# A change to a kernel

A Trainium2 kernel in raw Bass. Each change is traced through the code before it is run; then its result is given, and at the end why.

## The inputs

From the reference program:

~~~python
D_MODEL = 2048
BATCH = 1
SEQ = 256
DEPTH = 1
CHUNK = 64
HEAD_DIM = 128
SWA_Q_HEADS = 8
SWA_KV_HEADS = 2
WINDOW = 128
WINDOW_CHUNKS = WINDOW // CHUNK
SB_HEADS = 8
SB_BLOCK = 128
DN_HEADS = 8
DN_CONV = 4
SWA_Q_W = SWA_Q_HEADS * HEAD_DIM
SWA_KV_W = SWA_KV_HEADS * HEAD_DIM
SB_W = SB_HEADS * HEAD_DIM
DN_W = DN_HEADS * HEAD_DIM
IN_WIDTHS = (SWA_Q_W, SWA_KV_W, SWA_KV_W,
             SB_W, SB_W, SB_W,
             3 * DN_W, DN_HEADS, DN_HEADS, DN_W,
             D_MODEL, D_MODEL, D_MODEL)
N_IN = sum(IN_WIDTHS)
N_GROUPS = 4
EXPERTS_PER_GROUP = 8
N_EXPERTS = N_GROUPS * EXPERTS_PER_GROUP
TOP_K = 2
D_EXPERT = 512
MOE_BLOCK = 128
PLE_DIM = 256
kernel_name = "hybrid_swa_stickbreak_gdn_hiermoe"
~~~

The reference program's inputs, by name, type and shape:

~~~text
x: float32 [1, 256, 2048]
p: float32 [1, 1, 256, 256]
mix_norm: float32 [1, 2048]
w_in: float32 [1, 2048, 14864]
swa_q_norm: float32 [1, 128]
swa_k_norm: float32 [1, 128]
swa_sinks: float32 [1, 8]
sb_q_norm: float32 [1, 128]
sb_k_norm: float32 [1, 128]
dn_conv: float32 [1, 4, 3072]
dn_a_log: float32 [1, 8]
dn_dt_bias: float32 [1, 8]
dn_out_norm: float32 [1, 128]
w_branch_a: float32 [1, 1024, 2048]
w_branch_b: float32 [1, 1024, 2048]
w_branch_c: float32 [1, 1024, 2048]
w_out: float32 [1, 2048, 2048]
ffn_norm: float32 [1, 2048]
w_group: float32 [1, 2048, 4]
b_group: float32 [1, 4]
w_router: float32 [1, 2048, 32]
b_router: float32 [1, 32]
w_e_gate: float32 [1, 32, 2048, 512]
w_e_up: float32 [1, 32, 2048, 512]
w_e_down: float32 [1, 32, 512, 2048]
ple_norm: float32 [1, 2048]
w_ple_gate: float32 [1, 2048, 2048]
w_ple_proj: float32 [1, 256, 2048]
~~~

## The kernel

This version passes the check below. Parts that the changes do not touch are left out, as marked.

~~~python
import concourse.bass as bass
from concourse import mybir
from contextlib import ExitStack
F32 = mybir.dt.float32
F32R = mybir.dt.float32r
I32 = mybir.dt.int32
ALU = mybir.AluOpType
ACT = mybir.ActivationFunctionType
AX = mybir.AxisListType
ds = bass.ds
P = 128
D = 2048
KT = D // P
S = 256
TT = S // P
CH = 64
NCH = S // CH
NH = 8
SWQ, SWK, SWV = 0, 1024, 1280
SBQ, SBK, SBV = 1536, 2560, 3584
DNQ, DNK, DNV, DNAB, DNZ = 4608, 5632, 6656, 7680, 7696
GATE = 8720
N_IN = GATE + 3 * D
NE, NG, EPG = 32, 4, 8
DE = 512
WIN = 32
NSLOT = 2 * S
PLE = 256
HS = P ** -0.5
EPS = 1e-6
BIG = 1e30
F_NGC, F_BETA, F_BEG, F_KD, F_SINK, F_CONV = 0, 2, 4, 6, 8, 9
NF = 21
SMALL = 20
EXP_LN_SET = 6
PAIRS, PRO = 4, 4
NG_U, NU = 72, 88
def gate_units(i):
    return range(4) if i == 0 else range(6 * i - 2, 6 * i + 2)
def branch_units(i):
    return range(6 * i + 8, 6 * i + 10) if i < 11 else range(70, 72)
def out_units(n):
    return range(NG_U + 4 * n, NG_U + 4 * n + 4)
FIRST = 17
TRANSPOSE_AT = (26, 44, 62, 73)
PL_PIECE = (0, 1, 3, 4)
CHUNK_BANK = (0, 1, 2, 3, 4, 5, 0, 1)
ACC_BANK = (6, 4, 2, 0)
CHUNK_ORDER = (0, 1, 4, 5, 2, 3, 6, 7)
def hybrid_trunk(nc, x, p, mix_norm, w_in, swa_q_norm, swa_k_norm, swa_sinks, sb_q_norm, sb_k_norm, dn_conv,
                 dn_a_log, dn_dt_bias, dn_out_norm, w_branch_a, w_branch_b, w_branch_c, w_out, ffn_norm, w_group,
                 b_group, w_router, b_router, w_e_gate, w_e_up, w_e_down, ple_norm, w_ple_gate, w_ple_proj, out):
    ctx = ExitStack()
    with ctx:
        def sb(name, shape, dt=F32):
            return ctx.enter_context(nc.sbuf_tensor(name, shape, dt))
        sems = {}
        base = {name: (group, i) for group, names in (
            ("pool_step", ("ab_zero", "iota", "ident", "consts")),
            ("pe_step", ("ksw_ss", "rows_bc", "abT", "vT", "ab_tok", "gc", "lT_mm", "logits", "pT_mm", "counts", "places", "slots")),
            ("act_step", ("x_rms0", "x_rms", "ksw_sq", "ksw_rt", "v_raw", "abT_sb", "vt_sw", "ab_sp", "gc_exp", "x1_rms", "gexps")),
            ("dve_step", ("eps", "rb", "kT_sw", "ab_v", "g", "gc_sb", "maxes", "chosen", "pT", "windows",
                          "jobs"))) for i, name in enumerate(names)}
        base.update(x3T_in=("xnT_in", 8))
        for b in range(PAIRS):
            base[f"ufull{b}"] = (f"full{b}", 16 * (1 + 2 * NH))
        base["u_hi"], base["u_lo"] = ("w_hi", PRO + 8 * NH), ("v_lo", 4 * NH + 2)
        for b in PL_PIECE:
            base[f"plfull{b}"] = (f"mfull{b}", 16 * (NE // 2 if b < 2 else NE))
        def sem(name):
            name = base.get(name, (name, 0))[0]
            if name not in sems:
                sems[name] = ctx.enter_context(nc.semaphore(name))
            return sems[name]
        def event(name, n):
            name, before = base.get(name, (name, 0))
            return sem(name), n + before
        ring_at = -(-nc.sbuf_base // 32) * 32
        ring = sb("ring", [P, 24576])
# ... lines 80 to 92 left out
        def tmp(n):
            for a in arenas:
                if a[1] + n <= a[2]:
                    a[1] += n
                    return a[0][:, a[1] - n:a[1]]
            raise MemoryError(n)
        cv, ex = tmp(768), tmp(768)
# ... lines 100 to 102 left out
        za, sp = tmp(384), tmp(384)
# ... lines 104 to 165 left out
        unit_slot = [ring[:, 2048 * i:2048 * i + 2048].rearrange("p (t n) -> p t n", t=4) for i in range(PAIRS)]
# ... lines 167 to 176 left out
        uh, ul = ([w[:].rearrange("p t n -> p (t n)").rearrange("p (k n) -> p k n", k=4) for w in ws] for ws in (wh, wl))
# ... lines 178 to 183 left out
        m_flat = [ring[:, 4096 * i:4096 * i + 4096].rearrange("p (a n) -> p a n", a=1) for i in range(6)]
        m_flat += [xnT[:, :, :].rearrange("p t s -> p (t s)").rearrange("p (a n) -> p a n", a=1),
                   mo[:, 4096:8192].rearrange("p (a n) -> p a n", a=1),
                   up_odd[:].rearrange("p (a n) -> p a n", a=1)]
        m_gu = [m_flat[i][:, 0, :].rearrange("p (t n) -> p t n", t=8) for i in range(9)]
        m_down = [ring[:, 4096 * i:4096 * i + 4096].rearrange("p (a t n) -> p a t n", a=1, t=2) for i in (4, 5)]
        NPL = 8
# ... lines 191 to 194 left out
        bank = [ctx.enter_context(nc.psum_tensor(f"bank{i}", [P, 512], F32)) for i in range(8)]
        BLOCKS = (slice(0, CH), slice(CH, P))
# ... lines 197 to 204 left out
        w_out_v = w_out.rearrange("a (t p) n -> p (a t) n", p=P)
        weg_v = w_e_gate.rearrange("a e (p t) n -> p (a e) (t n)", p=P)
        weu_v = w_e_up.rearrange("a e (p t) n -> p (a e) (t n)", p=P)
        wed_v = w_e_down.rearrange("a e (t p) n -> p (a e) t n", p=P)
        wpg_v = w_ple_gate.rearrange("a (t p) n -> p (a t) n", p=P)
        wpp_v = w_ple_proj.rearrange("a (t p) n -> p (a t) n", p=P)
        out_v = out.rearrange("a (t p) n -> p (a t) n", p=P)
        def tile_cols(s, h):
            return (DNQ, DNK, DNV, SBV, SBQ, SBK, DNZ, SWQ)[s] + h * P
        ctx.enter_context(nc.allow_non_contiguous_dma(reason="small parameters by partition"))
        block = ctx.enter_context(nc.Block())
        @block.sync
        def _(sp):
# ... lines 218 to 236 left out
            small += [(convw[:, :, j:j + 1], dn_conv[:, j, :].rearrange("a (c p) -> p c a", p=P)) for j in range(4)]
            for i, (to, of) in enumerate(small):
                sp.dma_start(to, of).then_inc(sem("small_in"), 16)
            assert len(small) == SMALL
            for s in range(8):
                sp.wait_ge(*event("tile_mm", s + 1))
                sp.dma_start(slot[s % PAIRS], w_in_v[:, :, ds(tile_cols(s, 0), P)]).then_inc(sem(f"full{s % PAIRS}"), 16)
            with sp.Fori(1, NH) as h:
                for s in range(8):
                    sp.wait_ge(*event("tile_mm", 8 * h + s + 1))
                    sp.dma_start(slot[s % PAIRS], w_in_v[:, :, ds(tile_cols(s, 1) + (h - 1) * P, P)])\
                        .then_inc(sem(f"full{s % PAIRS}"), 16)
            def unit_load(u):
                if u < PAIRS:
                    sp.wait_ge(*event("tile_mm", 8 * NH + u + 1))
                else:
                    sp.wait_ge(*event("unit_mm", u - PAIRS + 1))
                if u >= NG_U:
                    n, k = (u - NG_U) // 4, 4 * ((u - NG_U) % 4)
                    of = w_out_v[:, k:k + 4, 512 * n:512 * n + 512]
                else:
                    for i in range(12):
                        n, b = i // 3, i % 3
                        if u in gate_units(i):
                            k = 4 * (u - gate_units(i)[0])
                            of = w_in_v[:, k:k + 4, GATE + b * D + 512 * n:GATE + b * D + 512 * n + 512]
                        if u in branch_units(i):
                            k = 4 * (u - branch_units(i)[0])
                            of = w_br_v[b][:, k:k + 4, 512 * n:512 * n + 512]
                sp.dma_start(unit_slot[u % PAIRS], of).then_inc(sem(f"ufull{u % PAIRS}"), 16)
            def expert_piece(i, e, odd=0):
                if isinstance(e, int) and e == 0 and i < 2:
                    return sp.dma_start(m_flat[i], weu_v[:, ds(e, 1), i * 4096:i * 4096 + 4096])
                if isinstance(e, int) and e == 0 and i < 4:
                    return sp.dma_start(m_flat[i], weg_v[:, ds(e, 1), (i - 2) * 4096:(i - 2) * 4096 + 4096])
                if i < 2:
                    return sp.dma_start(m_flat[i + 6 * odd], weg_v[:, ds(e, 1), i * 4096:i * 4096 + 4096])
                if i < 4:
                    return sp.dma_start(m_flat[i + 6 * odd if i == 2 else i], weu_v[:, ds(e, 1), (i - 2) * 4096:(i - 2) * 4096 + 4096])
                return sp.dma_start(m_down[i - 4], wed_v[:, ds(e, 1), 2 * (i - 4):2 * (i - 4) + 2, :])
            for u in range(NU):
                unit_load(u)
                if u == 60:
                    expert_piece(2, 1, 1).then_inc(sem("mfull8"), 16)
                if u == 74:
                    for j in range(TT):
                        sp.dma_start(pin[:, j, :], p.rearrange("l a (t p) n -> p (l a t) n", p=P)[:, j, :])\
                            .then_inc(sem("p_in"), 16)
                    sp.wait_ge(*event("unit_mm", gate_units(11)[3] + 1))
                    sp.dma_start(x_tok[:], x.rearrange("a (t p) n -> p (a t) n", p=P)).then_inc(sem("x_in"), 16)
                if u in (78, 80):
                    i = 4 + (u - 78) // 2
                    sp.wait_ge(*event("mT_lo", 8))
                    expert_piece(i, 0).then_inc(sem(f"mfull{i}"), 16)
                if u in (82, 84):
                    i = (u - 82) // 2
                    sp.wait_ge(*event("unit_mm", NG_U))
                    expert_piece(i, 1, 1).then_inc(sem(f"mfull{i + 6}"), 16)
            for i in (0, 2, 1, 3):
                sp.wait_ge(*event("unit_mm", NU - 2 + 2 * (i % 2)))
                expert_piece(i, 0).then_inc(sem(f"mfull{i}"), 16)
            sp.dma_start(wpp, wpp_v).then_inc(sem("wpp_in"), 16)
            sp.wait_ge(*event("jobs", 1))
            def blocks_before(e):
                return sp.value_load(jobs[0:1, 1, ds(e, 1)], min_val=1, max_val=64)
            def later_pieces(h, odd, skip_up=False):
                e = 2 * h + odd
                first = isinstance(h, int) and h == 0
                if not first:
                    before = blocks_before(e - 1)
                    for i in range(3):
                        if skip_up and i == 2:
                            continue
                        sp.wait_ge(*event(f"mused{i}", before))
# ... lines 311 to 340 left out
        def _(pool):
            sel_ = pool.affine_select
            pool.iota(ioi, pattern=[[1, NSLOT + WIN]], base=0, channel_multiplier=0)
            pool.memset(r_dn, 0.0).then_inc(sem("ab_zero"), 1)
            pool.memset(ident[:], 0.0)
# ... lines 346 to 352 left out
            pool.tensor_copy(iota[:], ioi).then_inc(sem("iota"), 1)
            sel_(out=ident[:], in_=ident[:], compare_op=ALU.not_equal, fill=1.0, base=0, pattern=[[-1, P]],
                 channel_multiplier=1).then_inc(sem("ident"), 1)
            sel_(out=negL[:], in_=nones[:], compare_op=ALU.is_ge, fill=0.0, base=0, pattern=[[-1, P]], channel_multiplier=1)
            sel_(out=upper[:], in_=ones[:], compare_op=ALU.is_gt, fill=0.0, base=0, pattern=[[1, P]], channel_multiplier=-1)
            for b in (0, 2):
                sel_(out=capsb[:, b, :], in_=capsb[:, b, :], compare_op=ALU.is_gt, fill=-BIG, base=0,
                     pattern=[[1, P]], channel_multiplier=-1)
            sel_(out=capdn, in_=capdn, compare_op=ALU.is_ge, fill=-BIG, base=0, pattern=[[1, P]], channel_multiplier=-1)
# ... lines 362 to 375 left out
            def lo(p, t):
                pool.wait_ge(*event("w_hi", t + 1))
                pool.tensor_tensor(wl[p][:], slot[p], wh[p][:], ALU.subtract).then_inc(sem("w_lo"), 1)
            for k in range(0, KT, 4):
                pool.wait_ge(*event("x_hi", k // 4 + 1))
# ... lines 381 to 383 left out
            def lo_pieces(p, t):
                pool.wait_ge(*event("w_hi", t + 1))
                for k in range(0, KT, 4):
                    i = pool.tensor_tensor(wl[p][:, k:k + 4, :], slot[p][:, k:k + 4, :], wh[p][:, k:k + 4, :], ALU.subtract)
                i.then_inc(sem("w_lo"), 1)
# ... lines 389 to 399 left out
        def _(pe):
            mm = pe.matmul
            pe.wait_ge(*event("ident", 1))
            def transposes(src, ready, evac, base):
                for i in range(8):
                    t, k = i // 4, 4 * (i % 4)
                    if i % 4 == 0:
                        pe.wait_ge(*event(ready, base // 4 + t + 1))
                    if i >= 4:
                        pe.wait_ge(*event(evac, base + i - 3))
                    for j in range(4):
                        m = pe.transpose(bank[2 + i % 4][:, j * P:j * P + P], src(t, k + j), ident[:])
                    m.then_inc(sem(evac + "_in"), 1)
# ... lines 413 to 449 left out
            PIECES = ((0, 6), (6, 12), (12, 20), (20, 32))
            def wide(h, q, hold=None):
                s = q // 4
                p, to = s % PAIRS, bank[s % 2]
                if q % 4 == 0:
                    if not (isinstance(h, int) and 8 * h + s < 2):
                        pe.wait_ge(*event("raw", 8 * h + s - 1))
                    pe.wait_ge(*event("w_hi", 8 * h + s + PRO + 1))
                for i in range(*PIECES[q % 4]):
                    if i == KT:
                        pe.wait_ge(*(event("v_lo", 4 * h + s // 2 + 4) if s % 2 == 0 else event("w_lo", 4 * h + s // 2 + 2)))
                    if hold and i == PIECES[q % 4][1] - 1:
                        hold()
                    if i < KT:
                        m = mm(to[:].rearrange("p (a n) -> p a n", a=2), wh[p][:, i, :], xhl[:, :, i, :], start=(i == 0), stop=False,
                               skip_group_check=True)
                    else:
                        m = mm(to[:, 0:S], wl[p][:, i - KT, :], xh[:, i - KT, :], start=False, stop=(i == 2 * KT - 1),
                               skip_group_check=True)
                if q % 4 == 3:
                    m.then_inc(sem("tile_mm"), 1)
# ... lines 471 to 605 left out
            mm(bank[7][:, 16:32], sufc, gt[:, 4, :], start=True, stop=True).then_inc(sem("gc"), 1)
            def row_products(of):
                for g in range(4):
                    m = mm(bank[3 + g][:], ones[32 * g:32 * g + 32, :], of[32 * g:32 * g + 32, 0:512], start=True, stop=True)
                m.then_inc(sem("row_mm"), 1)
            for q in range(5, 32):
                wide(0, q)
                if q == 7:
                    pe.wait_ge(*event("row_cols", 1))
                    for i in range(2):
                        m = pe.transpose(bank[2][:, i * P:i * P + P], row_cols[:, i, :], ident[:])
                    m.then_inc(sem("rows_T"), 1)
                if q == 11:
                    pe.wait_ge(*event("row_diag", 1))
                    row_products(cv)
                if q == 15:
                    pe.wait_ge(*event("row_diag", 2))
                    pe.wait_ge(*event("Gb", 4))
                    row_products(ex)
            with pe.Fori(1, NH) as h:
                mix(h - 1, h, lambda q, hold=None: wide(h, q, hold))
            def unit(u, to, hi, lo, k0, first, last, a=0, b=24, hold=None):
                p = u % PAIRS
                steps = [(x_, w_, t, k) for x_, w_ in ((hi, uh), (lo, uh), (hi, ul)) for t in range(TT) for k in range(4)]
                if a == 0:
                    pe.wait_ge(*event("u_hi", u + 1))
                for j in range(a, b):
                    x_, w_, t, k = steps[j]
                    if j == 16 and u == 1:
                        pe.wait_ge(*event("w_lo", 4 * NH + 2))
                    elif j == 16:
                        pe.wait_ge(*event("u_lo", u + 1 if u else 2))
                    if hold and j == b - 1:
                        hold()
                    m = mm(to[t][:], x_(k0 + k, t), w_[p][:, k, :], start=(first and j < 8 and k == 0),
                           stop=(last and j >= 16 and k == 3))
                if b == 24:
                    m.then_inc(sem("unit_mm"), 1)
            tok = lambda t: slice(t * P, t * P + P)
            def gate_unit(i, j, a=0, b=24, hold=None):
                unit(gate_units(i)[j], bank[2 * (i % 2):2 * (i % 2) + 2], lambda k, t: xh[:, k, tok(t)],
                     lambda k, t: xl[:, k, tok(t)], 4 * j, j == 0, j == 3, a, b, hold)
            def first_gates(q, hold=None):
                if q == 0:
                    pe.wait_ge(*event("raw", 8 * NH))
                if q == FIRST:
                    pe.wait_ge(*event("sb_out", NH))
                i, q0, n = (0, 0, FIRST) if q < FIRST else (1, FIRST, 32 - FIRST)
                at, end = 96 * (q - q0) // n, 96 * (q - q0 + 1) // n
                while at < end:
                    b = min(end, at // 24 * 24 + 24)
                    gate_unit(i, at // 24, at % 24, b - at // 24 * 24, hold if b == end else None)
                    at = b
            mix(NH - 1, NH, first_gates)
            def gate(i):
                if i >= 2:
                    pe.wait_ge(*event("gsig", 2 * i - 2))
                for j in range(4):
                    gate_unit(i, j)
            def branch(i):
                b = i % 3
                if i == 11:
                    pe.wait_ge(*event("mT_lo", 6))
                elif i >= 1:
                    pe.wait_ge(*event("prod", 2 * i))
                if i < 3:
                    pe.wait_ge(*event("o_hi", b + 1))
                    pe.wait_ge(*event("o_lo", b + 1))
                for j in range(2):
                    unit(branch_units(i)[j], bank[6:8] if i in (0, 11) else bank[4:6], lambda k, t: oh[:, b, k, tok(t)],
                         lambda k, t: ol[:, b, k, tok(t)], 4 * j, j == 0, j == 1)
            def merged_transposes(n):
                for t in range(TT):
                    pe.wait_ge(*event("merging", 6 * n + 5 + t))
                    if n:
                        pe.wait_ge(*event("mT_lo", 2 * n - 1 + t))
                    for j in range(4):
                        m = pe.transpose(bank[6 + t][:, j * P:j * P + P], macc[t][:, j * P:j * P + P], ident[:])
                    m.then_inc(sem("mT_in"), 1)
# ... lines 685 to 690 left out
            def x1_transposes(n):
                for t in range(TT):
                    pe.wait_ge(*event("x1", 2 * n + t + 1))
                    if n:
                        pe.wait_ge(*event("x1T", 2 * n - 1 + t))
                    for j in range(4):
                        m = pe.transpose(bank[4 + t][:, j * P:j * P + P], x_tok[:, t, (4 * n + j) * P:(4 * n + j) * P + P], ident[:])
                    m.then_inc(sem("x1T_in"), 1)
            def part_logits(n):
                pe.wait_ge(*event("x1T", 2 * n + 2))
                for k in range(4):
                    m = mm(bank[6][0:NG + NE, 0:S], wr[:, 4 * n + k, :], x1T[n % 2][:, k, :], start=(n + k == 0),
                           stop=(n == 2 and k == 3))
                if n == 2:
                    m.then_inc(sem("lT_mm"), 1)
                else:
                    m.then_inc(sem("lT_part"), 1)
# ... lines 708 to 737 left out
            O = rt[:, 6]
# ... lines 739 to 751 left out
            def combine(v, t):
                if t == 0:
                    pe.wait_ge(*event("y", v))
                pe.wait_ge(*event("x2", 2 * v - 1 + t))
                for j in range(4):
                    m = mm(bank[4 + j][:], swT[32 * j:32 * j + 32, t, :], ysb[32 * j:32 * j + 32, :], start=True, stop=True)
                return m
            def window(v, gate_full, full, odd, first=False):
# ... lines 760 to 773 left out
                for i, b in ((0, 0), (1, 0), (2, 1), (3, 1)):
                    piece, n = (at[i] + 6 * odd, gate_full) if i < 3 else (at[i], full)
                    pe.wait_ge(*event(f"mfull{piece}", n))
                    for k in range(8):
                        for j in range(4):
                            m = mm(bank[b][32 * j:32 * j + 32, 0:P], xw[:, 8 * (i % 2) + k, :],
                                   m_gu[piece][:, k, j * P:j * P + P], start=(i % 2 == 0 and k == 0),
                                   stop=(i % 2 == 1 and k == 7))
                            if i == 2 and k == 0 and j == 0:
                                m.then_inc(sem(f"mused{at[1]}"), 1)
                    if i == 1:
# ... lines 785 to 811 left out
            def expert(h, odd):
                e = 2 * h + odd
                gate_full, full = (h + 1) * 16, (e + 1) * 16
                first = isinstance(h, int) and e == 0
                w0 = 0 if first else pe.value_load(jobs[0:1, 1, ds(e, 1)], min_val=0, max_val=64)
                more = pe.value_load(jobs[0:1, 0, ds(e, 1)], min_val=0, max_val=7)
                with pe.Fori(0, more + 1) as w:
                    window(w0 + w + 1, gate_full, full, odd, first)
            def ple_part(n):
                for t in range(TT):
                    for j in range(2):
                        m = mm(bank[t][:], kT_sw[:, j, t * P:t * P + P], wpp[:, j, ds(n * 512, 512)],
                               start=(j == 0), stop=(j == 1))
                m.then_inc(sem("pple_mm"), 1)
            pe.wait_ge(*event("jobs", 1))
            pe.wait_ge(*event("h_tok", 2))
            pe.wait_ge(*event("wpp_in", 16))
            expert(0, 0)
            expert(0, 1)
            expert(1, 0)
            expert(1, 1)
            with pe.Fori(2, 6) as h:
                for odd in range(2):
                    expert(h, odd)
                ple_part(h - 2)
            with pe.Fori(6, NE // 2) as h:
                for odd in range(2):
                    expert(h, odd)
            more = pe.value_load(jobs[0:1, 0, NE - 1:NE], min_val=0, max_val=7)
            w0 = pe.value_load(jobs[0:1, 1, NE - 1:NE], min_val=0, max_val=64)
            def last_rows(i):
                t, j = i // 4, i % 4
                if i >= 6:
                    pe.wait_ge(*event("x3_lo", i - 5))
                mm(bank[CHUNK_BANK[i]][:], swT[32 * j:32 * j + 32, t, :], ysb[32 * j:32 * j + 32, :], start=True, stop=True)\
                    .then_inc(sem("last_mm"), 1)
            def chunk_T(i):
                t, j = i // 4, i % 4
                pe.wait_ge(*event("x2_last", i + 1))
                for k in range(4):
                    m = pe.transpose(bank[CHUNK_BANK[i]][:, k * P:k * P + P],
                                     x_tok[:, t, (4 * j + k) * P:(4 * j + k) * P + P], ident[:])
                m.then_inc(sem("x3T_in"), 1)
            def ple_mm(u, t, product, ks=range(8), first=False, last=False):
                x_, w_ = ((x3h, plh[u % 2]), (x3l, plh[u % 2]), (x3h, pll[u % 4]))[product]
                for k in ks:
                    m = mm(bank[ACC_BANK[u // 2] + t][:], x_[:, 8 * (u % 2) + k, t * P:t * P + P], w_[:, k, :],
                           start=(first and k == 0), stop=(last and k == 7))
                return m
            pe.wait_ge(*event("y", w0 + more + 2))
            pe.wait_ge(*event("x2", 2 * (w0 + more) + 3))
# ... lines 863 to 868 left out
            for q in range(4):
# ... lines 870 to 874 left out
                for product in range(2):
                    for t in range(TT):
                        pe.wait_ge(*event(("x3_hi", "x3_lo")[product], CHUNK_ORDER.index(4 * t + q) + 1))
                        m = ple_mm(u, t, product, ks, first=(q == 0 and product == 0))
                if q % 2:
                    m.then_inc(sem("plh_used"), 1)
# ... lines 881 to 885 left out
            for u in range(2, NPL - 1):
                pe.wait_ge(*event("p_hi", 2 * u + 2))
                for product in range(3):
                    if product == 2:
                        pe.wait_ge(*event("p_lo", u + 1))
                    for t in range(TT):
                        m = ple_mm(u, t, product, first=(u % 2 == 0 and product == 0), last=(u % 2 == 1 and product == 2))
                    if product == 1:
                        m.then_inc(sem("plh_used"), 1)
# ... lines 895 to 902 left out
        def bc(ap, shape):
            return ap.to_broadcast(shape)
        @block.scalar
        def _(act):
            def f(out, in_, func, **kw):
                return act.activation(out, in_, func, **kw)
            def load_exp_ln():
                act.add_instruction(mybir.InstLoadActFuncSet(act_func_set_id=EXP_LN_SET, name=nc.get_next_instruction_name(),
                                                             engine=mybir.EngineType.Activation))
            def inverse_root(to, of, scale):
                f(to, of, ACT.Ln, scale=scale, bias=epsb[:, 0:1])
                act.drain()
                return f(to, to, ACT.Exp, scale=-0.5)
# ... lines 916 to 922 left out
            def hi(h, s):
                p, before = s % PAIRS, 0 if isinstance(h, int) and h < 0 else 1 + 2 * h + s // PAIRS
                act.wait_ge(*event(f"full{p}", 16 * (before + 1)))
                f(wh[p][:], slot[p], ACT.Copy).then_inc(sem("w_hi"), 1)
            def x_hi(t):
                for k in range(0, KT, 4):
                    act.wait_ge(*event("xnT", 4 * t + k // 4 + 1))
                    f(xh[:, k:k + 4, t * P:t * P + P], xnT[:, k:k + 4, t * P:t * P + P], ACT.Copy).then_inc(sem("x_hi"), 1)
# ... lines 931 to 960 left out
            def decay_rows(g):
                act.wait_ge(*event("row_mm", 1))
                t, hq = g // 2, g % 2
                f(Gb[:, 4 * hq:4 * hq + 4, t * P:t * P + P], bank[3 + g][:].rearrange("p (h n) -> p h n", h=4), ACT.Copy)\
                    .then_inc(sem("Gb"), 1)
            def mix(n, evac, hi, sigmoid_conv):
# ... lines 967 to 994 left out
                f(decT, decT, ACT.Exp).then_inc(sem("dn_dec"), 1)
                f(eG, Gb[:, ds(n - 1, 1), P:S].rearrange("p a s -> p (a s)"), ACT.Exp).then_inc(sem("dn_eg"), 1)
                act.wait_ge(*event("dn_kv", n))
                f(kbg, bank[6][:, P:S], ACT.Copy, scale=hs[:, F_BEG + 1:F_BEG + 2])
# ... lines 999 to 1018 left out
                for r in range(5):
# ... lines 1020 to 1022 left out
                    if r == 0:
                        act.wait_ge(*event("sw_av", n))
                        f(outs[:, 0, ds(n - 1, 1), :].rearrange("p a s -> p (a s)"), bank[2][:, 0:S], ACT.Copy)\
                            .then_inc(sem("sw_out"), 1)
                    if r == 3:
# ... lines 1028 to 1031 left out
                    if r == 2:
                        evac(3)
                        act.wait_ge(*event("sb_av", n))
                        f(outs[:, 1, ds(n - 1, 1), :].rearrange("p a s -> p (a s)"), bank[2][:, S:2 * S], ACT.Copy)\
                            .then_inc(sem("sb_out"), 1)
                act.wait_ge(*event("dn_y", n))
# ... lines 1038 to 1050 left out
                act.wait_ge(*event("dn_oss", n))
                inverse_root(r_dn[:, 0:S], bank[5][:, 0:S], 1.0 / P).then_inc(sem("dn_ort"), 1)
            def conv_sig(n):
                act.wait_ge(*event("dn_conv", n))
                f(ex, cv, ACT.Sigmoid).then_inc(sem("dn_sig"), 1)
            for s in range(8):
                hi(0, s + 2)
                if s == 2:
                    for g in range(4):
                        decay_rows(g)
                if s == 5:
                    conv_sig(1)
            with act.Fori(1, NH) as h:
                mix(h, lambda s: None, lambda s: hi(h, s), lambda: conv_sig(h + 1))
            def unit_hi(u):
                act.wait_ge(*event(f"ufull{u % PAIRS}", 16 * (u // PAIRS + 1)))
                f(uh[u % PAIRS], unit_slot[u % PAIRS], ACT.Copy).then_inc(sem("u_hi"), 1)
            def sig(i):
                act.wait_ge(*event("unit_mm", gate_units(i)[3] + 1))
                if i:
                    act.wait_ge(*event("merging", 2 * i))
                for t in range(TT):
                    f(esig[t], bank[2 * (i % 2) + t][:], ACT.Sigmoid).then_inc(sem("gsig"), 1)
            def merged_hi(n):
                for t in range(TT):
                    act.wait_ge(*event("mT_in", 2 * n + t + 1))
                    f(mh[:, 4 * n:4 * n + 4, t * P:t * P + P], bank[6 + t][:].rearrange("p (k n) -> p k n", k=4), ACT.Copy)\
                        .then_inc(sem("mT_hi"), 1)
            def x1_squares(n):
                for t in range(TT):
                    act.wait_ge(*event("x1", 2 * n + t + 1))
                    f(ysb, x_tok[:, t, n * 512:n * 512 + 512], ACT.Square,
                      accum_out=sm[:, 4 * t + n:4 * t + n + 1])
                    act.drain()
            def o_hi(b):
                f(oh[:, b, :, :], outs[:, b, :, :], ACT.Copy).then_inc(sem("o_hi"), 1)
# ... lines 1087 to 1090 left out
            for u in range(11, NU):
                if u % 6 == 1 and 13 <= u <= 73:
                    sig((u - 7) // 6)
                if u - 3 in TRANSPOSE_AT:
# ... lines 1095 to 1117 left out
            def window(v):
                act.wait_ge(*event("gate_mm", v))
                f(eg, bank[0][:, 0:P], ACT.Sigmoid).then_inc(sem("gate_sig"), 1)
                act.wait_ge(*event("swT_mm", v))
                f(swT, bank[2][:, 0:S].rearrange("p (t n) -> p t n", t=TT), ACT.Copy).then_inc(sem("swT"), 1)
                act.wait_ge(*event("hT_mm", v))
                f(hT, bank[2][:, S:S + P], ACT.Copy).then_inc(sem("hidT"), 1)
                act.wait_ge(*event("y_mm", v))
                f(ysb, bank[3][:], ACT.Copy).then_inc(sem("y"), 1)
            act.wait_ge(*event("jobs", 1))
            with act.Fori(0, NE) as e:
                more = act.value_load(jobs[0:1, 0, ds(e, 1)], min_val=0, max_val=7)
                w0 = act.value_load(jobs[0:1, 1, ds(e, 1)], min_val=0, max_val=64)
                with act.Fori(0, more + 1) as w:
                    window(w0 + w + 1)
            def chunk_hi(i):
                t, j = i // 4, i % 4
                act.wait_ge(*event("x3T_in", i + 1))
                f(x3h[:, 4 * j:4 * j + 4, t * P:t * P + P], bank[CHUNK_BANK[i]][:].rearrange("p (k n) -> p k n", k=4), ACT.Copy)\
                    .then_inc(sem("x3_hi"), 1)
            def ple_hi(q):
                u, half = q // 2, q % 2
                if half == 0:
                    act.wait_ge(*event(f"plfull{PL_PIECE[u % 4]}", 16 * (u // 4 + 1)))
                    if u >= 2:
                        act.wait_ge(*event("plh_used", u - 1))
                        act.wait_ge(*event("p_lo", u - 1))
                for k in range(4 * half, 4 * half + 4):
                    i = f(plh[u % 2][:, k, :], pl_slot[u % 4][:, k, :], ACT.Copy,
                          scale=ngp[:, 8 * (u % 2) + k:8 * (u % 2) + k + 1])
                i.then_inc(sem("p_hi"), 1)
# ... lines 1149 to 1177 left out
        def _(dve):
            tt, ts, stt = dve.tensor_tensor, dve.tensor_scalar, dve.scalar_tensor_tensor
            def nxt():
                dve.drain()
# ... lines 1182 to 1189 left out
            def x_norm(t):
                dve.wait_ge(*event("x_rms" if t else "x_rms0", 1))
                ts(x_n[:, t, :], x_tok[:, t, :], rs2[:, 4 + t:5 + t], None, ALU.mult).then_inc(sem("x_n"), 1)
            x_norm(0)
            dve.wait_ge(*event("ng_in", 16))
            for i in range(8):
                t, k = i // 4, 4 * (i % 4)
                if i == 2:
                    x_norm(1)
                dve.wait_ge(*event("xnT_in", i + 1))
                tt(xnT[:, k:k + 4, t * P:t * P + P], bank[2 + i % 4][:].rearrange("p (k n) -> p k n", k=4),
                   bc(ng[:, k:k + 4].unsqueeze(2), [P, 4, P]), ALU.mult).then_inc(sem("xnT"), 1)
            for k in range(0, KT, 4):
                dve.wait_ge(*event("x_hi", 5 + k // 4))
                tt(xl[:, k:k + 4, P:S], xnT[:, k:k + 4, P:S], xh[:, k:k + 4, P:S], ALU.subtract).then_inc(sem("x_lo1"), 1)
            def lo(p, t):
                dve.wait_ge(*event("w_hi", t + 1))
                tt(wl[p][:], slot[p], wh[p][:], ALU.subtract).then_inc(sem("v_lo"), 1)
            lo(0, 0)
            lo(2, 2)
# ... lines 1210 to 1245 left out
            def add_halves(s, h):
                to = (raw_dn[:, 0, 3:], raw_dn[:, 1, 3:], raw_dn[:, 2, 3:], raw_v, raw_sb[:, 0, :], raw_sb[:, 1, :],
                      raw_z, raw_sw)[s]
                dve.wait_ge(*event("tile_mm", 8 * h + s + PRO + 1))
                dve.tensor_reduce(to, bank[s % 2][:].rearrange("p (a n) -> p n a", a=2), AX.X, ALU.add).then_inc(sem("raw"), 1)
            def row_diag(i):
                tt((cv, ex)[i][:, 0:512].rearrange("p (h n) -> p h n", h=4),
                   bc(bank[2][:, i * P:i * P + P].unsqueeze(1), [P, 4, P]), bc(ab_sel[:, 0:4].unsqueeze(2), [P, 4, P]),
                   ALU.mult).then_inc(sem("row_diag"), 1)
            def neg_beta(g):
                t, hq = g // 2, g % 2
                tt(nBb[:, 4 * hq:4 * hq + 4, t * P:t * P + P], bank[3 + g][:].rearrange("p (h n) -> p h n", h=4),
                   bc(nmask.unsqueeze(1), [P, 4, P]), ALU.mult)
# ... lines 1259 to 1286 left out
            def silu(n):
                dve.wait_ge(*event("dn_sig", n))
                tt(cv, cv, ex, ALU.mult).then_inc(sem("dn_silu"), 1)
            def mix(n, next_tap, next_silu, lo, evac):
# ... lines 1291 to 1302 left out
                G = Gb[:, one, :].rearrange("p a s -> p (a s)")
# ... lines 1304 to 1323 left out
                nxt()
                ts(sm[:, 2:4], sm[:, 0:2], hs[:, F_SINK:F_SINK + 1], -1.0, ALU.max, ALU.mult).then_inc(sem("sw_max"), 1)
                dve.wait_ge(*event("dn_dec", n))
                dve.wait_ge(*event("dn_kk", n))
# ... lines 1328 to 1390 left out
            add_halves(4, 0)
            for j in range(4):
                tap(j, 1)
                if j == 1:
                    lo(2, 10)
                    add_halves(5, 0)
            silu(1)
            add_halves(6, 0)
            add_halves(7, 0)
            lo(0, 12)
            with dve.Fori(1, NH) as h:
                mix(h, lambda j: tap(j, h + 1), lambda: silu(h + 1), lambda s: lo(s % PAIRS, 8 * h + s + PRO) if s % 2 == 0 else None,
                    lambda s: add_halves(s, h))
            def unit_lo(u):
                dve.wait_ge(*event("u_hi", u + 1))
                tt(ul[u % PAIRS], unit_slot[u % PAIRS], uh[u % PAIRS], ALU.subtract).then_inc(sem("u_lo"), 1)
            def o_lo(b):
                dve.wait_ge(*event("o_hi", b + 1))
                tt(ol[:, b, :, :], outs[:, b, :, :], oh[:, b, :, :], ALU.subtract).then_inc(sem("o_lo"), 1)
            mix(NH, lambda j: None, lambda: o_lo(0), lambda s: (unit_lo(s), o_lo(1) if s == 8 else None), lambda s: None)
            def prod(i):
                b = i % 3
                dve.wait_ge(*event("gsig", 2 * i + 2))
                dve.wait_ge(*event("unit_mm", branch_units(i)[1] + 1))
                if i >= 3 and b == 0:
                    dve.wait_ge(*event("mT_in", 2 * (i // 3)))
                for t in range(TT):
                    tt(macc[t] if b == 0 else esig[t], esig[t], bank[(6 if i in (0, 11) else 4) + t][:], ALU.mult).then_inc(sem("prod"), 1)
                nxt()
                for t in range(TT):
                    if b:
# ... lines 1422 to 1424 left out
            def merged_lo(n):
                for t in range(TT):
                    dve.wait_ge(*event("mT_hi", 2 * n + t + 1))
                    tt(ml[:, 4 * n:4 * n + 4, t * P:t * P + P], bank[6 + t][:].rearrange("p (k n) -> p k n", k=4),
                       mh[:, 4 * n:4 * n + 4, t * P:t * P + P], ALU.subtract).then_inc(sem("mT_lo"), 1)
            def x1_add(n):
                dve.wait_ge(*event("unit_mm", out_units(n)[3] + 1))
                dve.wait_ge(*event("x_in", 16))
                for t in range(TT):
                    o = x_tok[:, t, n * 512:n * 512 + 512]
                    tt(o, o, bank[2 * (n % 2) + t][:], ALU.add).then_inc(sem("x1"), 1)
            def x1_evac(n):
                for t in range(TT):
                    dve.wait_ge(*event("x1T_in", 2 * n + t + 1))
                    if n == 2:
                        dve.wait_ge(*event("lT_part", 1))
                    if n == 3:
                        dve.wait_ge(*event("lT_part", 2))
                    tt(x1T[n % 2][:, :, t * P:t * P + P], bank[4 + t][:].rearrange("p (k n) -> p k n", k=4),
                       bc(ngr[:, 4 * n:4 * n + 4].unsqueeze(2), [P, 4, P]), ALU.mult).then_inc(sem("x1T"), 1)
            unit_lo(10)
            o_lo(2)
            for u in range(11, NU):
                if u % 6 == 1 and u >= 13 and (u - 13) // 6 < 11:
                    prod((u - 13) // 6)
                if u == 75:
# ... lines 1451 to 1462 left out
            R = lambda i: rsm[:, i, :]
# ... lines 1464 to 1468 left out
            g4 = rt[:, 0, :, 0:NG]
            dve.tensor_reduce(R(0), lg[:, :, 0:NG], AX.X, ALU.max)
            nxt()
            tt(g4, lg[:, :, 0:NG], b8(0, NG), ALU.is_equal)
# ... lines 1473 to 1492 left out
            def first_max(m, first, one_hot, scratch):
                dve.tensor_reduce(R(m), el, AX.X, ALU.max)
                nxt()
                tt(scratch, el, b8(m, NE), ALU.is_equal)
                nxt()
                tt(scratch, scratch, bc(desc[:, NG:].unsqueeze(1), [P, TT, NE]), ALU.mult)
                nxt()
                dve.tensor_reduce(R(first), scratch, AX.X, ALU.max)
                nxt()
                tt(one_hot, bc(desc[:, NG:].unsqueeze(1), [P, TT, NE]), b8(first, NE), ALU.is_equal)
                nxt()
# ... lines 1504 to 1507 left out
            first_max(4, 5, oh2, rt[:, 5])
            tt(R(7), R(4), R(2), ALU.subtract).then_inc(sem("maxes"), 1)
            O = rt[:, 6]
            tt(O, oh1, oh2, ALU.add).then_inc(sem("chosen"), 1)
# ... lines 1512 to 1537 left out
            nxt()
            ts(posw[:, 0:2, :], rt[:, 9], 1.0, None, ALU.subtract).then_inc(sem("hidden"), 1)
            dve.wait_ge(*event("slots", 1))
            dve.tensor_copy(jobs[0:1, 2, :], bank[2][0:1, 0:32])
            dve.tensor_copy(jobs[0:1, 1, :], bank[2][0:1, 32:64])
            ts(jobs[0:1, 0, :], bank[2][0:1, 64:96], 1.0, None, ALU.subtract).then_inc(sem("jobs"), 1)
            dve.engine_nop().then_inc(sem("x2"), 1)
            nxt()
            def projected(n):
                dve.wait_ge(*event("pple_mm", n + 1))
                for t in range(TT):
                    dve.tensor_copy(pple[:, t, ds(n * 512, 512)], bank[t][:])
            def add(v, t):
                dve.wait_ge(*event("c_mm", 2 * v - 1 + t))
                for j in range(4):
                    o = x_tok[:, t, j * 512:j * 512 + 512]
                    i = tt(o, o, bank[4 + j][:], ALU.add)
                i.then_inc(sem("x2"), 1)
# ... lines 1556 to 1576 left out
            def expert(e):
                if not isinstance(e, int):
                    w0 = dve.value_load(jobs[0:1, 1, ds(e, 1)], min_val=0, max_val=64)
                    c0 = dve.value_load(jobs[0:1, 2, ds(e, 1)], min_val=0, max_val=NSLOT)
                else:
                    w0 = c0 = 0
                more = dve.value_load(jobs[0:1, 0, ds(e, 1)], min_val=0, max_val=7)
                dve.tensor_copy(pw[:], posw[:, :, ds(e, 1)].rearrange("p a e -> p (a e)"))
                nxt()
                with dve.Fori(0, more + 1) as w:
                    c = nc.s_assert_within(c0 + w * WIN, 0, NSLOT, skip_runtime_bounds_check_because=
                                           "a window starts before its expert's last slot")
                    window(w0 + w + 1, c)
# ... lines 1590 to 1598 left out
            def chunk_add(i):
                t, j = i // 4, i % 4
                o = x_tok[:, t, j * 512:j * 512 + 512]
                dve.wait_ge(*event("last_mm", i + 1))
                tt(o, o, bank[CHUNK_BANK[i]][:], ALU.add).then_inc(sem("x2_last"), 1)
            def chunk_lo(i):
                t, j = i // 4, i % 4
                hi = x3h[:, 4 * j:4 * j + 4, t * P:t * P + P]
                dve.wait_ge(*event("x3_hi", CHUNK_ORDER.index(i) + 1))
                tt(x3l[:, 4 * j:4 * j + 4, t * P:t * P + P], bank[CHUNK_BANK[i]][:].rearrange("p (k n) -> p k n", k=4), hi,
                   ALU.subtract).then_inc(sem("x3_lo"), 1)
            def ple_lo(u):
                for k in range(8):
                    if k % 4 == 0:
                        dve.wait_ge(*event("p_hi", 2 * u + k // 4 + 1))
                    i = stt(pll[u % 4][:, k, :], pl_slot[u % 4][:, k, :], ngp[:, 8 * (u % 2) + k:8 * (u % 2) + k + 1],
                            plh[u % 2][:, k, :], ALU.mult, ALU.subtract)
                i.then_inc(sem("p_lo"), 1)
# ... lines 1617 to 1624 left out
            def result(n):
                for t in range(TT):
                    c = slice(n * 512, n * 512 + 512)
                    dve.wait_ge(*event("ple_sig", 2 * n + t + 1))
                    tt(pe_e[t], pe_e[t], pple[:, t, c], ALU.mult)
                    nxt()
                    tt(x_tok[:, t, c], x_tok[:, t, c], pe_e[t], ALU.add).then_inc(sem("result"), 1)
# ... lines 1632 to 1638 left out
_INS = ["x", "p", "mix_norm", "w_in", "swa_q_norm", "swa_k_norm", "swa_sinks", "sb_q_norm", "sb_k_norm", "dn_conv",
# ... lines 1640 to 1642 left out
def kernel(**inputs):
# ... lines 1644 to 1648 left out
    for name in _INS:
        a = _np.ascontiguousarray(inputs[name])
        arrays[f"in_{name}"] = a
        args.append(nc.dram_tensor(f"in_{name}", a.shape, mybir.dt.from_np(a.dtype), kind="ExternalInput").ap())
    args.append(nc.dram_tensor("out_0", (1, S, D), F32, kind="ExternalOutput").ap())
# ... lines 1654 to 1657 left out
~~~

## The check

Each version is built for the chip and then run in the instruction-level simulator with its race detector on. The run must end, and the outputs must be finite and agree with the reference within bounds. A version can fail by a data race, a semaphore race, a deadlock, NaN or inf, wrong values, a read of memory that it has not written, or a refusal by the build. The simulator fills memory that was never written with NaN and refuses most reads of bytes that still belong to an earlier tile.

## Change 1, to the kernel above

~~~diff
--- before.py
+++ after.py
@@ -41,6 +41,13 @@
     return range(6 * i + 8, 6 * i + 10) if i < 11 else range(70, 72)
 def out_units(n):
     return range(NG_U + 4 * n, NG_U + 4 * n + 4)
+OUT_RING = 3
+def unit_place(u):
+    return u % PAIRS if u < NG_U else (u - NG_U) % OUT_RING
+def unit_loads(u):
+    return sum(unit_place(i) == unit_place(u) for i in range(u + 1))
+def unit_ahead(u):
+    return max(i for i in range(-PAIRS, u) if (i % PAIRS if i < NG_U else (i - NG_U) % OUT_RING) == unit_place(u))
 FIRST = 17
 TRANSPOSE_AT = (26, 44, 62, 73)
 PL_PIECE = (0, 1, 3, 4)
@@ -61,7 +68,7 @@
             ("act_step", ("x_rms0", "x_rms", "ksw_sq", "ksw_rt", "v_raw", "abT_sb", "vt_sw", "ab_sp", "gc_exp", "x1_rms", "gexps")),
             ("dve_step", ("eps", "rb", "kT_sw", "ab_v", "g", "gc_sb", "maxes", "chosen", "pT", "windows",
                           "jobs"))) for i, name in enumerate(names)}
-        base.update(x3T_in=("xnT_in", 8))
+        base.update(half_in=("x_in0", 16), x3T_in=("xnT_in", 8))
         for b in range(PAIRS):
             base[f"ufull{b}"] = (f"full{b}", 16 * (1 + 2 * NH))
         base["u_hi"], base["u_lo"] = ("w_hi", PRO + 8 * NH), ("v_lo", 4 * NH + 2)
@@ -250,7 +257,7 @@
                 if u < PAIRS:
                     sp.wait_ge(*event("tile_mm", 8 * NH + u + 1))
                 else:
-                    sp.wait_ge(*event("unit_mm", u - PAIRS + 1))
+                    sp.wait_ge(*event("unit_mm", unit_ahead(u) + 1))
                 if u >= NG_U:
                     n, k = (u - NG_U) // 4, 4 * ((u - NG_U) % 4)
                     of = w_out_v[:, k:k + 4, 512 * n:512 * n + 512]
@@ -263,12 +270,11 @@
                         if u in branch_units(i):
                             k = 4 * (u - branch_units(i)[0])
                             of = w_br_v[b][:, k:k + 4, 512 * n:512 * n + 512]
-                sp.dma_start(unit_slot[u % PAIRS], of).then_inc(sem(f"ufull{u % PAIRS}"), 16)
+                sp.dma_start(unit_slot[unit_place(u)], of).then_inc(sem(f"ufull{unit_place(u)}"), 16)
             def expert_piece(i, e, odd=0):
-                if isinstance(e, int) and e == 0 and i < 2:
-                    return sp.dma_start(m_flat[i], weu_v[:, ds(e, 1), i * 4096:i * 4096 + 4096])
                 if isinstance(e, int) and e == 0 and i < 4:
-                    return sp.dma_start(m_flat[i], weg_v[:, ds(e, 1), (i - 2) * 4096:(i - 2) * 4096 + 4096])
+                    of, n = (weu_v if i < 2 else weg_v)[:, ds(e, 1), i % 2 * 4096:i % 2 * 4096 + 4096], 2048 if i % 2 else 4096
+                    return sp.dma_start(m_flat[i][:, :, 0:n], of[:, :, 0:n])
                 if i < 2:
                     return sp.dma_start(m_flat[i + 6 * odd], weg_v[:, ds(e, 1), i * 4096:i * 4096 + 4096])
                 if i < 4:
@@ -288,6 +294,11 @@
                     i = 4 + (u - 78) // 2
                     sp.wait_ge(*event("mT_lo", 8))
                     expert_piece(i, 0).then_inc(sem(f"mfull{i}"), 16)
+                if u in (76, 77):
+                    i = 1 + 2 * (u - 76)
+                    sp.wait_ge(*event("unit_mm", NG_U))
+                    sp.dma_start(m_flat[i][:, :, 2048:4096], (weu_v if i < 2 else weg_v)[:, 0:1, 6144:8192])\
+                      .then_inc(sem("half_in"), 16)
                 if u in (82, 84):
                     i = (u - 82) // 2
                     sp.wait_ge(*event("unit_mm", NG_U))
@@ -625,7 +636,7 @@
             with pe.Fori(1, NH) as h:
                 mix(h - 1, h, lambda q, hold=None: wide(h, q, hold))
             def unit(u, to, hi, lo, k0, first, last, a=0, b=24, hold=None):
-                p = u % PAIRS
+                p = unit_place(u)
                 steps = [(x_, w_, t, k) for x_, w_ in ((hi, uh), (lo, uh), (hi, ul)) for t in range(TT) for k in range(4)]
                 if a == 0:
                     pe.wait_ge(*event("u_hi", u + 1))
@@ -826,6 +837,7 @@
             pe.wait_ge(*event("jobs", 1))
             pe.wait_ge(*event("h_tok", 2))
             pe.wait_ge(*event("wpp_in", 16))
+            pe.wait_ge(*event("half_in", 32))
             expert(0, 0)
             expert(0, 1)
             expert(1, 0)
@@ -1063,8 +1075,8 @@
             with act.Fori(1, NH) as h:
                 mix(h, lambda s: None, lambda s: hi(h, s), lambda: conv_sig(h + 1))
             def unit_hi(u):
-                act.wait_ge(*event(f"ufull{u % PAIRS}", 16 * (u // PAIRS + 1)))
-                f(uh[u % PAIRS], unit_slot[u % PAIRS], ACT.Copy).then_inc(sem("u_hi"), 1)
+                act.wait_ge(*event(f"ufull{unit_place(u)}", 16 * unit_loads(u)))
+                f(uh[unit_place(u)], unit_slot[unit_place(u)], ACT.Copy).then_inc(sem("u_hi"), 1)
             def sig(i):
                 act.wait_ge(*event("unit_mm", gate_units(i)[3] + 1))
                 if i:
@@ -1403,7 +1415,8 @@
                     lambda s: add_halves(s, h))
             def unit_lo(u):
                 dve.wait_ge(*event("u_hi", u + 1))
-                tt(ul[u % PAIRS], unit_slot[u % PAIRS], uh[u % PAIRS], ALU.subtract).then_inc(sem("u_lo"), 1)
+                p = unit_place(u)
+                tt(ul[p], unit_slot[p], uh[p], ALU.subtract).then_inc(sem("u_lo"), 1)
             def o_lo(b):
                 dve.wait_ge(*event("o_hi", b + 1))
                 tt(ol[:, b, :, :], outs[:, b, :, :], oh[:, b, :, :], ALU.subtract).then_inc(sem("o_lo"), 1)
~~~

### Trace

1. Hunks in order.
 - New helpers: `unit_place`, `unit_loads` and `unit_ahead`. Units 72..87 go round three slots instead of four.
 - `base` gains `half_in=("x_in0", 16)`.
 - `unit_load` waits on `unit_ahead(u) + 1` and writes `unit_slot[unit_place(u)]` with semaphore `ufull{unit_place(u)}`.
 - `expert_piece` for e == 0, i < 4: pieces 1 and 3 load only 2048 columns, pieces 0 and 2 still 4096.
 - At u = 76 and 77, the upper halves of `m_flat[1]` and `m_flat[3]` are loaded, counted on `half_in`.
 - PE `unit` takes p from `unit_place`, and PE waits `half_in` 32 before `expert(0, 0)`.
 - `unit_hi` and `unit_lo` index by `unit_place`, and the DMA count becomes `16 * unit_loads(u)`.

2. Slot map. For u < 72 the slot is u % 4, so 68, 69, 70, 71 use 0, 1, 2, 3. Then 72→0, 73→1, 74→2, 75→0, 76→1, 77→2, and so on. At the end (84-72)=12→0, 85→1, 86→2, and (87-72)=15→0. `unit_slot[i]` is `ring[:, 2048*i : 2048*i+2048]`, so slot 0 is columns 0..2047 and slot 3 is columns 6144..8191.

3. Is `unit_ahead` right at the boundaries? For u = 72, place 0, the largest earlier unit with place 0 is 68, giving wait `unit_mm` 69. For 73 it is 69 (wait 70), for 74 it is 70 (wait 71). For 75 it is 72 (wait 73), and for 87 it is 84 (wait 85). A middle trip, u = 40, gives 36 and wait 37, equal to the old 40-4+1. The negative part of the range only serves u < 4, where Python's modulo makes -4..-1 map to 0..3. That result is only used from u = 4 on. Slot reuse between units is therefore ordered behind the last matmul reading the slot.

4. Do the DMA counts match? Slot 0 receives 18 loads from units 0..68, then 72, 75, 78, 81, 84, 87. `unit_loads(72)` is 19 and `unit_loads(87)` is 24. `unit_hi` waits 16 times that plus the base of `full0`, which `ufull0` also applies. For u < 72 it equals u // 4 + 1. Load 87 is issued only after `unit_mm` 85, which follows `unit_hi(84)`, so no two in-flight loads share one count. Closed by `event(f"ufull{unit_place(u)}", 16 * unit_loads(u))`.

5. Are the early upper halves safe? `m_flat[1]` is ring 4096..8191, and its upper half 6144..8191 is exactly slot 3. Slot 3's last unit is 71, and `sp.wait_ge(*event("unit_mm", NG_U))` waits for 72 completed units, so unit 71's matmuls are done. For `m_flat[3]`, the upper half is ring 14336..16383. The allocation of `wh` is left out. If it is ring 8192..16383, which fits the old final waits, that half is `wh[3]`, likewise last used by unit 71. Nothing printed contradicts this.

6. Source slices and shapes. Piece 1 covers weu columns 4096..8191, with the short form taking 4096..6143. The extra DMA takes 6144..8191. Destination and source are both [128, 1, 2048]. The same holds for piece 3 with weg, since `i % 2 * 4096` is 4096 and the upper source is 6144:8192. Pieces 0 and 2 start at 0 and take 4096 columns, as before. All bytes of the four buffers are written once, and the operands are plain DMAs.

7. Does `half_in` count soundly? Its base is 16 on `x_in0`, and two DMAs add 32, so PE waits for 48. The Trainium skill's DMA page says only the full increment means all data landed; a wait for both full increments satisfies that. Whether `x_in0` received exactly 16 before is in left-out lines; the name with the base 16 is consistent with it.

8. Deadlock? At u = 76 sp waits `unit_mm` 74 and then 72; at 77 it waits `unit_mm` 75 and then 72. At u = 74 it waits 71 and then `gate_units(11)[3] + 1` = 68. Units 72..74 are already loaded when sp waits 73 for unit 75. No unit needs a later load, so no cycle appears.

9. What follows the last unit? The unchanged loop is `for i in (0, 2, 1, 3): sp.wait_ge(*event("unit_mm", NU - 2 + 2 * (i % 2)))`, then `expert_piece(i, 0)`. Pieces 0 and 2 wait for 86, pieces 1 and 3 for 88. A count of 86 means units 0..85 are finished. In the old map, units 86 and 87 were in slots 2 and 3, outside `m_flat[0]` (ring 0..4095, slots 0 and 1). In the new map unit 87 is in slot 0. Is piece 0 still safe?

10. Trace it. sp issues unit 87's load into ring 0..2047 after `unit_mm` 85. It then waits `unit_mm` 86, signalled by PE at the end of unit 85, and issues `m_flat[0][:, :, 0:4096]`, which writes ring 0..4095. Unit 87's readers are `unit_hi(87)` (`f(uh[0], unit_slot[0], ACT.Copy)`), waiting for `ufull0`, and `unit_lo(87)` (`tt(ul[0], unit_slot[0], uh[0], ...)`), waiting for `u_hi`. Neither is implied by `unit_mm` 86, because PE signals that without needing anything of unit 87.

11. Could some other wait order them? Between load 87 and piece 0 in sp's program the only wait is that `unit_mm` 86. The u in (82, 84) blocks lie earlier. Same-queue issue is no help: the DMA page says two DMAs on the same engine and queue are not ordered in their writes, only the completion semaphore orders them. So piece 0's write is unordered with load 87's write, with ACT's read and with DVE's read of the same 2048 columns. No printed line closes this.

12. Piece 2 likewise: `m_flat[2]` is ring 8192..12287, also released at 86. With the layout inferred in step 5 it holds `uh[0]`, which unit 87 now writes by `unit_hi` and PE reads as weights. That is a second overlap, resting on left-out lines, while the slot 0 overlap rests on printed ones.

13. Pieces 1 and 3, short now, wait 88, and slot 2's last unit 86 is then finished; these are sound.

14. Ranking. The overlap of expert piece 0 with unit 87 in slot 0 lacks any ordering on every schedule, so the race detector should report it. Wrong values may also follow if the expert data arrives before the copies, but that depends on timing and comes after the detector. The forecast is a data race on ring columns 0..2047.

Verdict before the run: it fails with a data race (chance of passing: 3 in 100).

### Result

The version failed with a data race.

~~~text
RaceCondition: Single-core race (core 0)
WRITE(ring) without proper synchronization with prior op READ(ring) which is Activation instruction #594, but this WRITE is only synchronized with Activation instructions through #590. The current op is SDMA packets on HWDGE queue of SP (qSPDynamicHW) engines 0,1,2,3,4,5,6,7,8,9,10,11,12,13,14,15 (#189 on engine 0).
Prior Instruction I-7371 : ACT Activation wait:S[full0]>=656 out=[dt.float32r@wh0_50_set:[[2048, 128], [1, 2048]]] in=[dt.float32@ring_set:[[24576, 128], [1, 2048]], 0, 1, 0] func=ActivationFunctionType.Copy  update:S[w_hi]++1
Current Instruction I-388 :  SP DMACopy wait:S[unit_mm]>=86 out=[dt.float32@ring_set:[[24576, 128], [1, 4096]]] in=[dt.float32@in_w_e_up_set:[[8192, 128], [1, 4096]]] queue=qSPDynamicHW mode=Copy oob_is_err=True cce_op=AluOpType.bypass single_packet=False ant_dge_precooked=True  update:S[mfull0]+=16
~~~

## Trying a fix

Steps 9 to 11 found it. `full0` 656 is 272 + 16 * 24, so Activation #594 is unit 87's `unit_hi`; the DMA with `unit_mm` 86 is piece 0. Pieces 0 and 2 need 88. Pieces 1 and 3, now short, need 87.

~~~diff
--- before.py
+++ after.py
@@ -304,6 +304,6 @@
                     sp.wait_ge(*event("unit_mm", NG_U))
                     expert_piece(i, 1, 1).then_inc(sem(f"mfull{i + 6}"), 16)
-            for i in (0, 2, 1, 3):
-                sp.wait_ge(*event("unit_mm", NU - 2 + 2 * (i % 2)))
+            for i in (1, 3, 0, 2):
+                sp.wait_ge(*event("unit_mm", NU - i % 2))
                 expert_piece(i, 0).then_inc(sem(f"mfull{i}"), 16)
             sp.dma_start(wpp, wpp_v).then_inc(sem("wpp_in"), 16)
~~~

Count 88 follows unit 87's matmuls, which wait for its `u_hi` and `u_lo`, so every reader of slot 0 is done before piece 0. Pieces 1 and 3 wait 87, after unit 86, the last in slot 2. `wpp` still follows 88, and no semaphore total changes. Unit 87 needs none of these loads, so no cycle arises. The risk left is the likely `wh` layout or a later race that the first hid. Chance of passing: 90 in 100.

The patched version passed the check.

The pass bears out the forecast: with 88 for pieces 0 and 2 and 87 for pieces 1 and 3 the check reports no race; it was not run on a chip. The patch cures the fault and keeps the three-slot ring and early halves. It gives up a start at 86, also for piece 0's columns 2048..4095, free since unit 85. "Pieces 0 and 2 need 88" is, for piece 2, a guess at left-out lines, as is piece 3's 87.

## Why change 1 failed

A load may overwrite a ring slot only after a wait that covers every reader of the slot's last unit. Before the change the four-slot map kept units 86 and 87 out of piece 0's bytes, so the fixed count was enough. `(u - NG_U) % OUT_RING` took that away.

A chip is exposed too: no semaphore orders ACT's read before this write. Actual corruption there was not run.

The trace in hindsight. The forecast was right. Steps 9 to 11 decided it, and the reported pair, piece 0's write with ACT's read, is one of the three in step 11. The error printed does not settle step 12's second overlap, of piece 2 with unit 87's high part. It rests, like step 5, on the left-out placement of `wh`. If that placement holds, the patched version lacks that overlap too, since piece 2 also waits for 88. Step 7's single 16 on `x_in0` also rested on left-out lines. The unordered write against unit 87's own load and DVE's read follows from the code but is not named by the message.

To carry over. When a buffer ring changes its length or phase, recompute the last user of each slot and compare it with the fixed-count waits of later writes to the same bytes, including waits that the change leaves untouched.
